# A change to a kernel

A Trainium2 kernel in Tile. Each change is traced through the code before it is run; then its result is given, and at the end why.

## The inputs

From the reference program:

~~~python
D_MODEL = 2048
BATCH = 1
SEQ = 256
DEPTH = 1
DEC_BATCH = 8
DEC_SEQ = 4
PAST_LEN = 2048
PAGE_SIZE = 128
LRU_WIDTH = D_MODEL // 2
LRU_BLOCKS = 8
LRU_BS = LRU_WIDTH // LRU_BLOCKS
LRU_C = 8.0
CONV_W = 4
GLA_HEADS = 4
GLA_DK = D_MODEL // 4 // GLA_HEADS
GLA_DV = D_MODEL // 2 // GLA_HEADS
GLA_RANK = 16
GLA_TAU = 16.0
GLA_CHUNK = 64
MLSTM_HEADS = 4
MLSTM_WIDTH = D_MODEL // 2
MLSTM_DH = MLSTM_WIDTH // MLSTM_HEADS
MLSTM_QKV_BS = 4
MLSTM_NB = MLSTM_WIDTH // MLSTM_QKV_BS
MLSTM_CHUNK = 64
D_FF = 4 * D_MODEL
N_BRANCH = 3
EPS = 1e-6
SPLIT_SIZES = (LRU_WIDTH, GLA_HEADS * GLA_DK, GLA_HEADS * GLA_DK, GLA_HEADS * GLA_DV, GLA_RANK,
               GLA_HEADS * GLA_DV, MLSTM_WIDTH, MLSTM_WIDTH, 2 * MLSTM_HEADS, N_BRANCH * D_MODEL)
D_IN = (LRU_WIDTH + 2 * GLA_HEADS * GLA_DK + 2 * GLA_HEADS * GLA_DV + GLA_RANK
        + 2 * MLSTM_WIDTH + 2 * MLSTM_HEADS + N_BRANCH * D_MODEL)
kernel_name = 'hybrid_rglru_gla_mlstm_decoder_step'
~~~

The reference program's inputs, by name, type and shape:

~~~text
x_prompt: float32 [1, 256, 2048]
x_sample: float32 [8, 4, 2048]
c_prompt: float32 [1, 2048]
c_sample: float32 [8, 2048]
state_lru_h: float32 [1, 8, 1024]
state_lru_conv: float32 [1, 8, 3, 1024]
state_gla: float32 [1, 8, 4, 128, 256]
state_mlstm_C: float32 [1, 8, 4, 256, 256]
state_mlstm_n: float32 [1, 8, 4, 256]
state_mlstm_m: float32 [1, 8, 4]
state_mlstm_conv: float32 [1, 8, 3, 1024]
w_ada: float32 [1, 2048, 12288]
b_ada: float32 [1, 12288]
g_norm1: float32 [1, 2048]
g_norm2: float32 [1, 2048]
w_in: float32 [1, 2048, 12312]
lru_conv_w: float32 [1, 4, 1024]
lru_conv_b: float32 [1, 1024]
lru_w_a: float32 [1, 8, 128, 128]
lru_b_a: float32 [1, 1024]
lru_w_x: float32 [1, 8, 128, 128]
lru_b_x: float32 [1, 1024]
lru_lam: float32 [1, 1024]
gla_w_g2: float32 [1, 16, 512]
gla_b_g: float32 [1, 512]
gla_g_norm: float32 [1, 256]
ml_conv_w: float32 [1, 4, 1024]
ml_conv_b: float32 [1, 1024]
ml_w_q: float32 [1, 256, 4, 4]
ml_w_k: float32 [1, 256, 4, 4]
ml_w_v: float32 [1, 256, 4, 4]
ml_b_if: float32 [1, 8]
ml_g_norm: float32 [1, 256]
w_br_lru: float32 [1, 1024, 2048]
w_br_gla: float32 [1, 1024, 2048]
w_br_ml: float32 [1, 1024, 2048]
w_out: float32 [1, 2048, 2048]
w_ff1: float32 [1, 2048, 8192]
w_ff2: float32 [1, 8192, 2048]
g_final: float32 [2048]
~~~

## The kernel

This version passes the check below. Parts that the changes do not touch are left out, as marked.

~~~python
# ... lines 1 to 5 stand in the diff
from concourse._compat import with_exitstack
F32 = mybir.dt.float32
F32R = mybir.dt.float32r
AF = mybir.ActivationFunctionType
ALU = mybir.AluOpType
AX = mybir.AxisListType
P = 128
D = 2048
KT = D // P
NP = 256
NB = 8
TS = 4
NS = NB * TS
N = NP + NS
EPS = 1e-6
BIG = 3.4028235e38
SH1, SC1, GT1, SH2, SC2, GT2 = range(6)
F16 = mybir.dt.float16
BF16 = mybir.dt.bfloat16
I32 = mybir.dt.int32
# ... lines 26 to 31 left out
def _offsets(spec):
    off, at = {}, 0
# ... lines 34 to 37 left out
COFF, CW = _offsets(CONSTS)
POFF, PW = _offsets(PARAMS)
B_LRU, B_Q, B_GATE, B_MX, B_MO, B_MG = 0, 2, 6, 8, 10, 12
@with_exitstack
def trunk(ctx, tc, io):
    nc = tc.nc
    PSUM = bass.MemoryType.PSUM
    V, S, G, T, Q = nc.vector, nc.scalar, nc.gpsimd, nc.tensor, nc.sync
    cp = ctx.enter_context(tc.tile_pool(name="cp", bufs=1))
    big = ctx.enter_context(tc.tile_pool(name="big", bufs=1))
    wp = ctx.enter_context(tc.tile_pool(name="wp", bufs=3))
    sp = ctx.enter_context(tc.tile_pool(name="sp", bufs=2))
    pm = ctx.enter_context(tc.tile_pool(name="pm", bufs=4, space=PSUM))
    px = ctx.enter_context(tc.tile_pool(name="px", bufs=2, space=PSUM))
    pi = ctx.enter_context(tc.tile_pool(name="pi", bufs=1, space=PSUM))
    pa = ctx.enter_context(tc.tile_pool(name="pa", bufs=1, space=PSUM))
    ring = ctx.enter_context(tc.tile_pool(name="ring", bufs=1))
    ctx.enter_context(tc.manual_schedule(engines={mybir.EngineType.SP}))
    uid = [0]
    def nm(s):
# ... lines 58 to 64 stand in the diff
        return px.tile([P, 512], F32, tag="px", name=nm("px"))
    def longp():
        return pi.tile([P, 512], F32, tag="pi", name=nm("pi"))
    def sc(shape, tag, bufs=2):
        return sp.tile(shape, F32, tag=tag, name=nm(tag), bufs=bufs)
    con = cp.tile([P, CW], F32, tag="con", name="con")
# ... lines 71 to 73 left out
    def C(n):
        a, w = COFF[n]
        return con[:, a:a + w]
    def Pm(n):
        a, w = POFF[n]
        return par[:, a:a + w]
# ... lines 80 to 85 stand in the diff
        return sp.tile([P, N], F32, tag=f"r_{n}", name=nm("row"), bufs=1)
    def t288(dt=F32):
        return sp.tile([P, N], dt, tag="t288", name=nm("t288"), bufs=5)
    def resets(t, val, one, step):
# ... lines 90 to 94 left out
        def f(h):
            T.matmul(p[:, 0:w], ident[:, 32 * h:32 * h + 1].to_broadcast([P, P]), r[:, 0:w], start=True, stop=True)
        return f
    at = {"raw": (None,), "hi": (None,), "lo": (None,), "n": 0}
    bufs = {"raw": 3, "hi": 3, "lo": 3}
    def weight_tile(kind):
        i = at[kind][at["n"] % len(at[kind])]
        dt = F32 if kind == "raw" else F32R
        if i is None:
            return wp.tile([P, 1024], dt, tag=kind, name=nm(kind), bufs=bufs[kind])
        if i == "st":
            return sp.tile([P, 1028], dt, tag="st", name=nm("st"), bufs=2)[:, 0:1024]
        return flat(slot(i, dt))[:, 0:1024]
# ... lines 108 to 114 stand in the diff
            with tc.high_priority() if ahead else nullcontext():
                raw, hi, lo = (t.rearrange("p (k m) -> p k m", k=kg) for t in weight_tiles())
                Q.dma_start(raw, w[blk, g0 + g].rearrange("p (k m) -> p k m", k=kg))
# ... lines 118 to 123 stand in the diff
                xh, xl = act(k)
                w, x = ((hi, xh), (hi, xl), (lo, xh))[i]
                pace["last"] = T.matmul(ps, w[:, kk, ms], x, start=k == k0 and i == 0, stop=k == kt - 1 and i == 2)
            if behind and g == 0:
# ... lines 128 to 134 left out
            if behind and g == 1:
                for m in range(nm_t):
                    for kk in range(kg):
                        for i in range(2):
                            with tc.issue_after(pace["last"].ins):
                                part(m, kk, i)
            for m in range(nm_t):
                for kk in range(kg):
                    for i in range(2 if behind and g == 1 else 0, 3):
                        part(m, kk, i)
# ... lines 145 to 151 stand in the diff
    def run(gen):
        for _ in gen:
            if pace["every"]:
                if pace["n"] >= 0:
                    step(pace["every"][pace["n"] % len(pace["every"])])
                pace["n"] += 1
            for g in list(side):
                with tc.high_priority(), ExitStack() as behind:
                    for e in ("last", "lo", "hi", "prod"):
                        behind.enter_context(tc.issue_after(pace[e].ins))
                    if next(g, side) is side:
                        side.remove(g)
# ... lines 164 to 168 left out
        while g in side:
# ... lines 170 to 173 left out
    S.activation(th9, ct, AF.Tanh, scale=0.5)
# ... lines 175 to 178 left out
    def words(a, i, dt):
        return a.bitcast(dt).rearrange("p (a two) -> p a two", two=2)[:, :, i]
# ... lines 181 to 188 left out
        V.tensor_tensor(out=r, in0=silc[:, 0:cols], in1=words(silc[:, 0:cols], 1, BF16), op=ALU.subtract)
        V.tensor_copy(o[:, :, 9:18], c3(words(r, 1, BF16)))
        V.tensor_tensor(out=q, in0=r, in1=words(r, 1, BF16), op=ALU.subtract)
        V.tensor_copy(o[:, :, 18:27], c3(q))
    mod = cp.tile([P, 6, KT, 9], F32, tag="mod", name="mod")
    modf = mod.rearrange("p j k c -> p (j k c)")
# ... lines 195 to 199 left out
    slots = {"ids": (None,), "n": 1, "queue": Q}
# ... lines 201 to 213 left out
            return [sp.tile([P, 1028], F32, tag="st", name=nm("st"), bufs=2)[:, 0:1024] for _ in range(2)]
# ... lines 215 to 217 left out
    def cond_product(name, load, each, cols, stat, finish, kt=KT):
# ... lines 219 to 221 left out
                acc_.append(pa.tile([P, 512], F32, tag="pa", name=nm("pa")))
# ... lines 223 to 247 left out
    high = {"ids": (None,), "n": 0}
# ... lines 249 to 254 left out
            high["xl"] = flat(big.tile([P, KT, N], F32, tag="xl", name=nm("xl")))[:, 0:4096].bitcast(F16)
# ... lines 256 to 273 left out
                acc_.append(pa.tile([P, 512], F32, tag="pa", name=nm("pa")))
# ... lines 275 to 301 left out
    def ada_finish(kind, n=8):
# ... lines 303 to 321 left out
    def ada_half(name, kind, h, parts=False):
# ... lines 323 to 357 left out
    held = []
# ... lines 359 to 375 left out
    also = {}
# ... lines 377 to 380 left out
    late = []
# ... lines 382 to 384 left out
    def visit(n=99):
        evaluate()
        for _ in range(min(n, len(held))):
            name, raw, products, end = held.pop(0)
            products(raw)
            if end:
                done.add(name)
                if name == "gt0":
                    late.append(end)
                else:
                    end()
    def step(cs):
        for c in cs:
            if c == "L":
                load_one()
            elif c == "E":
# ... lines 401 to 410 stand in the diff
        while n not in done:
            if not held:
                load_one()
            names = [u[0] for u in held]
            visit(len(names) - names[::-1].index(n) if n in names else 99)
    def sumsq(ps, x, k, s):
        if k == 0:
            S.activation(s, x, AF.Square)
            return
        sq = t288()
# ... lines 421 to 433 stand in the diff
        pace["sq"] = S.activation(sq, x, AF.Square)
        if 0 < k < KT - 4:
            G.tensor_tensor(out=s, in0=s, in1=sq, op=ALU.add)
        else:
            pair.append(sq)
        if k == KT - 1:
            with tc.issue_after(pace["last"].ins):
                for i, q in enumerate(pair):
                    T.matmul(ps[:, :N], ones, q, start=i == 0, stop=i == 4)
# ... lines 443 to 451 left out
    def rstd_of(ps):
        return inv_sqrt(row("lf"), ps[:, :N], bias=eps, scale=1.0 / D)
    def smp(a):
        return a[..., NP:N].rearrange("p k (b t) -> p k b t", b=NB)
    def split(dst_h, dst_l, src):
        n = src.shape[1]
        step = 2 if len(src.shape) == 3 else n
        for a in range(0, n, step):
            r = slice(a, min(a + step, n))
            S.activation(dst_h[:, r], src[:, r], AF.Copy)
            V.tensor_tensor(out=dst_l[:, r], in0=src[:, r], in1=dst_h[:, r].bitcast(F32), op=ALU.subtract)
# ... lines 463 to 468 left out
    xh = big.tile([P, KT, N], F32R, tag="xh", name="xh1")
    xl = big.tile([P, KT, N], F32R, tag="xl", name="xl1")
    ps = longp()
# ... lines 472 to 475 left out
    win = io["win"]
    def to_slot(dst, base):
        def f(m, p):
            S.copy(dst[:, base + m, :], p)
        return f
    slots.update(ids=(3, 4, 5, 6, 7, None, "st", "uh"), n=0)
# ... lines 482 to 495 left out
    def samples(x, r, kind, op, V=V):
        xs, h = x[:, :, NP:N], xh[:, r, NP:N]
        V.tensor_tensor(out=smp(x), in0=smp(x), in1=mod[:, kind, r, 1:9].unsqueeze(3).to_broadcast([P, 2, NB, TS]), op=op)
        V.tensor_copy(h, xs)
        return V.tensor_tensor(out=xl[:, r, NP:N], in0=xs, in1=h.bitcast(F32), op=ALU.subtract)
    def scale(k, order=None):
        def then(i):
            if order is not None:
                order[i.ins.engine] = i
            return i
        def now(e):
            return tc.issue_after(order[e].ins) if order and e in order else nullcontext()
        x, r = pair_of(k)
        A, W = mybir.EngineType.Activation, mybir.EngineType.DVE
        if order and W in order:
            samples(x, r, SC1, ALU.mult, G)
        else:
            then(samples(x, r, SC1, ALU.mult))
        for i in range(2):
            f = mod[:, SC1, k + i, 0:1]
            with now(A):
                then(S.activation(xh[:, k + i, 0:NP], x[:, i, 0:NP], AF.Copy, scale=f))
            with now(W):
                l = then(V.scalar_tensor_tensor(xl[:, k + i, 0:NP], x[:, i, 0:NP], f, xh[:, k + i, 0:NP].bitcast(F32), ALU.mult, ALU.subtract))
        return l
# ... lines 521 to 526 left out
        V.tensor_tensor(out=x[:, :, NP:N], in0=x[:, :, NP:N], in1=rs[:, NP:N].unsqueeze(1).to_broadcast([P, 2, NS]), op=ALU.mult)
# ... lines 528 to 535 left out
        def f(m, p):
            d = dst[:, base + m, :]
            V.tensor_tensor(out=d, in0=d, in1=p, op=ALU.add)
# ... lines 539 to 577 left out
    xs_, sums = [], []
    ssq, rs = row("rr"), row("lf")
    also.update(X=more_x, N=norm_part)
# ... lines 581 to 593 left out
        acc = f[:, 448:704].rearrange("p (k b t) -> p k b t", k=8, b=NB)
# ... lines 595 to 615 left out
        while not shifts or shifts[0] in side:
# ... lines 617 to 651 left out
        hb, ls2, ls4 = res
        while 0 not in final or 3 not in final:
# ... lines 654 to 661 left out
        ps = {}
# ... lines 663 to 684 left out
        st = sc([P, 8, NB], "lh0", 1)
        V.tensor_tensor(out=st, in0=aa[:, :, NP:N:TS], in1=Pm("h0").rearrange("p (k b) -> p k b", k=8), op=ALU.mult)
        V.tensor_tensor(out=thi[:, :, NP:N:TS], in0=thi[:, :, NP:N:TS], in1=st, op=ALU.add)
        V.memset(aa[:, :, NP:N:TS], 0.0)
        V.memset(aa[:, :, 0:1], 0.0)
        hh = slot(3)
# ... lines 691 to 705 left out
    blocks = [(B_Q, qk, 0), (B_Q + 1, qk, 4), (B_Q + 2, vv, 0), (B_Q + 3, vv, 4), (B_LRU, lx, 0), (B_LRU + 1, lx, 4)]
    every(". X X X NL NL NNL NNLF LL L LF L L L LF L L L LF L L L L FL L L L . FL L L L . FL L ZL FL L L . V" + 8 * " .")
    also.update(Z=lambda: slots.update(ids=(5, 6, None, 7), n=0))
# ... lines 709 to 714 left out
            banks = [misc(), misc()] + [pm.tile([P, 512], F32, tag="mm", name=nm("mm")) for _ in range(2)] if i % 2 else None
# ... lines 716 to 718 left out
                wn = sp.tile([P, 1028], F32, tag="st", name=nm("st"), bufs=2)[:, 0:512].rearrange("p (k c) -> p k c", k=KT)
                Q.dma_start(wn, io["wsm"].rearrange("p (k c) -> p k c", k=KT))
    drain("cora")
    visit()
    every("")
    slots.update(queue=G)
# ... lines 725 to 738 left out
        def f(m, p):
            th = t288()
            S.activation(th, p, AF.Tanh, scale=0.5)
            V.scalar_tensor_tensor(sg[:, base + m, :], th, 1.0, p, ALU.add, ALU.mult)
        return f
    every("L L L L V . . .")
    slots.update(ids=(6, 7, "st", None), n=0)
# ... lines 746 to 748 left out
        S.activation(tmp, p, AF.Abs, bias=bias)
# ... lines 750 to 759 left out
        V.tensor_tensor(out=dst, in0=src.unsqueeze(1).to_broadcast([P, 4, NS]), in1=C("head").unsqueeze(2).to_broadcast([P, 4, NS]), op=ALU.mult)
# ... lines 761 to 772 left out
        V.tensor_tensor(out=dst[1], in0=src, in1=dst[0].bitcast(F32), op=ALU.subtract)
# ... lines 774 to 787 left out
        V.tensor_tensor(out=dst, in0=t[0], in1=t[1], op=ALU.add)
# ... lines 789 to 795 left out
        V.tensor_tensor(out=t[:, 1], in0=r, in1=t[:, 0].bitcast(F32), op=ALU.subtract)
# ... lines 797 to 802 left out
        V.tensor_tensor(out=z[:, a], in0=z[:, a], in1=p[:, :N].unsqueeze(1).to_broadcast([P, 2, N]), op=ALU.mult)
# ... lines 804 to 810 left out
    def gla():
# ... lines 812 to 827 left out
        V.tensor_tensor(out=g_cs[:, 0:4], in0=g_cs[:, 0:4], in1=ee[:, 0:4], op=ALU.subtract)
# ... lines 829 to 838 left out
        V.tensor_tensor(out=dp, in0=csp[:, :, :, 63:64].to_broadcast([P, 4, 4, 64]), in1=csp, op=ALU.subtract)
        css, ds_ = smp(cs), smp(d_)
        V.tensor_tensor(out=ds_, in0=css[:, :, :, 3:4].to_broadcast([P, 4, NB, TS]), in1=css, op=ALU.subtract)
# ... lines 842 to 849 left out
        S.activation(d_, d_, AF.Exp, scale=TAU)
        kd = kk_[:, 0:4, :]
        V.tensor_tensor(out=kd, in0=ke, in1=d_, op=ALU.mult)
        yield
        V.tensor_tensor(out=ke, in0=ke, in1=ee[:, 4:8], op=ALU.mult)
# ... lines 855 to 876 left out
        V.tensor_tensor(out=asb, in0=p[:, P:P + NS], in1=C("slo"), op=ALU.max)
# ... lines 878 to 891 left out
        bb = flat(slot(9))
# ... lines 893 to 909 left out
                st = sp.tile([P, 1028], F32, tag="st", name=nm("st"), bufs=2)[:, 0:1024].rearrange("p (c e) -> p c e", c=4)
# ... lines 911 to 942 left out
        sq = [bb[:, h * N:h * N + N] for h in range(4)]
        rs, rhl = bb[:, 4 * N:5 * N], []
# ... lines 945 to 954 left out
            tiles[n] = sp.tile([P, 1028], F32, tag="st", name=nm("st"), bufs=2)
# ... lines 956 to 991 left out
        at = {}
# ... lines 993 to 1018 left out
        do(29, result, 2)
        do(29, result, 3)
        yield from steps(at)
        ygla.extend(y)
# ... lines 1023 to 1028 stand in the diff
                visit()
                slots.update(ids=(None,), n=0)
                every("L . V . . .", skip=5)
            if br == 0:
                gt = acc[b // 2][:, 4 * (b % 2):4 * (b % 2) + 4, :]
            elif br == 1:
# ... lines 1035 to 1041 stand in the diff
                gla_.append(beside(gla()))
            if br == 1 and b == 0:
                finish(gla_[0])
                slots.update(ids=("st",), n=0)
                silu_parts()
# ... lines 1047 to 1053 stand in the diff
                if br == 0:
                    V.scalar_tensor_tensor(a, gt[:, m, :], 1.0, p, ALU.add, ALU.mult)
                    return
# ... lines 1057 to 1067 stand in the diff
    gates_ = {}
    def gates():
        lf, gc, ar, mr, rt = (row(n) for n in ("lf", "gc", "ar", "mr", "rt"))
        one, big_ = resets(row("rr"), 0.0, 1.0, NP), None
        def gate_rows(i):
# ... lines 1073 to 1082 left out
        S.activation(rt, rt, AF.Exp, scale=-1.0)
        S.activation(rt, rt, AF.Ln, bias=1.0)
        yield
        V.tensor_tensor(out=lf, in0=lf, in1=rt, op=ALU.subtract)
        V.tensor_tensor_scan(gc, one, lf, 0.0, ALU.mult, ALU.add)
        yield
        V.tensor_tensor(out=ar, in0=ar, in1=gc, op=ALU.subtract)
# ... lines 1090 to 1093 left out
        V.tensor_tensor(out=rt[:, NP:N:TS], in0=ar[:, NP:N:TS], in1=m0, op=ALU.max)
# ... lines 1095 to 1097 left out
        V.tensor_tensor(out=gm, in0=gc, in1=mr, op=ALU.add)
# ... lines 1099 to 1104 left out
        S.activation(xr, gm, AF.Exp, scale=-1.0)
# ... lines 1106 to 1109 left out
        V.tensor_tensor(out=bt(rt[:, NP:N]), in0=bt(ar[:, NP:N]), in1=mrs[:, :, 3:4].to_broadcast([P, NB, TS]), op=ALU.subtract)
# ... lines 1111 to 1114 left out
        V.tensor_tensor(out=bt(srow[:, 2, :]), in0=m0.unsqueeze(2).to_broadcast([P, NB, TS]), in1=mrs, op=ALU.subtract)
# ... lines 1116 to 1120 left out
        V.tensor_tensor(out=srow, in0=srow, in1=eye.unsqueeze(1).to_broadcast([P, 3, NS]), op=ALU.mult)
        scol = sc([P, 3], "scol", 1)
        V.tensor_reduce(out=scol, in_=srow, axis=AX.X, op=ALU.add)
        csm = sc([P, 4, NB], "csm", 1)
        V.tensor_tensor(out=csm, in0=csr.unsqueeze(1).to_broadcast([P, 4, NB]), in1=C("hsel").unsqueeze(2).to_broadcast([P, 4, NB]), op=ALU.mult)
# ... lines 1126 to 1136 left out
        gates_.update(mr=mr, xr=xr, scol=scol, csb=csb, col=col)
# ... lines 1138 to 1144 left out
    def mlstm():
# ... lines 1146 to 1345 left out
        def update(n):
            h, q = n // 4, n % 4
            s4 = tiles[n].rearrange("p (b d e) -> p b d e", b=2, d=2)
            for i in range(2):
                b = 2 * q + i
                pu = misc().rearrange("p (d e) -> p d e", d=2)
                for d in range(2):
                    T.matmul(pu[:, d], kp[:, h, d * P:(d + 1) * P], vxs[h][:, b, :], start=True, stop=True)
                for d in range(2):
                    s = s4[:, i, d, 0:256]
                    V.scalar_tensor_tensor(s, s, csb[:, h, b:b + 1], pu[:, d], ALU.mult, ALU.add)
                s = s4[:, i, :, 256]
                V.scalar_tensor_tensor(s, s, csb[:, h, b:b + 1], pnb[:, h, :, b], ALU.mult, ALU.add)
# ... lines 1359 to 1399 left out
        def last():
# ... lines 1401 to 1427 left out
    for b in range(2):
        def ev_mo(m, p, b=b):
            S.activation(mo[:, 4 * b + m, :], p, AF.Tanh, scale=0.5)
        run(stream(win, B_MO + b, act1, KT, ev_mo))
# ... lines 1432 to 1450 stand in the diff
        bc = [P, NB, TS]
        V.tensor_tensor(out=t.rearrange("p (b t) -> p b t", b=NB), in0=z[:, NP:N].rearrange("p (b t) -> p b t", b=NB),
                        in1=mod[:, kind, k, 1:9].unsqueeze(2).to_broadcast(bc), op=ALU.mult)
        V.tensor_tensor(out=x[:, NP:N], in0=x[:, NP:N], in1=t, op=ALU.add)
    xf = []
    def scaled(b):
        x, f = (t[b // 2][:, 4 * (b % 2):4 * (b % 2) + 4, :] for t in (x2, xf))
# ... lines 1458 to 1553 stand in the diff
            if b <= 14:
                V.tensor_tensor(out=t, in0=t, in1=rs.unsqueeze(1).to_broadcast([P, b - a, N]), op=ALU.mult)
            else:
                for k in range(a, b):
# ... lines 1558 to 1582 left out
def kernel(**inputs):
# ... lines 1584 to 1586 left out
    I = {k: np.asarray(v) for k, v in inputs.items()}
    def pack(w, width=512):
        k, m = w.shape
        n = 1024 // width
        return np.ascontiguousarray(w.reshape(k // (n * P), n, P, m // width, width).transpose(3, 0, 2, 1, 4)).reshape(
            m // width, k // (n * P), P, 1024)
# ... lines 1593 to 1595 left out
    def flat(v):
        return v.reshape(v.shape[0], -1)
    wi = I["w_in"][0]
    win = np.concatenate([wi[:, 0:3072], wi[:, 3088:6160], wi[:, 6168:]], 1)
# ... lines 1600 to 1618 left out
    arrays = {
        "lst": np.ascontiguousarray(flat(fm(I["state_lru_conv"][0]))), "mst": np.ascontiguousarray(flat(fm(I["state_mlstm_conv"][0]))),
        "wg2": np.tile(np.pad(I["gla_w_g2"][0], ((8, 8), (0, 0))), (4, 1)),
        "x": np.ascontiguousarray(fm(x)), "ct": np.ascontiguousarray(fm(c)), "par": np.ascontiguousarray(par), "con": _consts(),
        "wada": np.ascontiguousarray(I["w_ada"][0].reshape(KT, P, 6, 2, 1024)[:, :, [GT1, SH2, SC2, GT2]].transpose(2, 3, 0, 1, 4)),
        "wq": np.ascontiguousarray(I["w_ada"][0].reshape(4, 4, P, 6, 4, 512)[:, :, :, [SC1, SH1]].transpose(3, 4, 0, 2, 1, 5)).reshape(2, 4, 4, P, 2048),
# ... lines 1625 to 1631 stand in the diff
    nc = _bacc.Bacc("TRN2", target_bir_lowering=False, num_devices=1, dynamic_dma_scratch_size=2048)
    io = {}
    for n, a in arrays.items():
        io[n] = nc.dram_tensor(n, a.shape, F32, kind="ExternalInput").ap()
    for n, s in OUTS.items():
        io[n] = nc.dram_tensor(n, s, F32, kind="ExternalOutput").ap()
# ... lines 1638 to 1656 left out
~~~

## The check

Each version is built for the chip and then run in the instruction-level simulator with its race detector on. The run must end, and the outputs must be finite and agree with the reference within bounds. A version can fail by a data race, a semaphore race, a deadlock, NaN or inf, wrong values, a read of memory that it has not written, or a refusal by the build. The simulator fills memory that was never written with NaN and refuses most reads of bytes that still belong to an earlier tile. Tile gives a tile its slot at its first write; tiles of one tag take their slots in the order in which the code first writes them, while other ready work may be reordered; a deadlock over slots is found when the kernel is built.

## Change 1, to the kernel above

~~~diff
--- before.py
+++ after.py
@@ -1,5 +1,5 @@
 import math
-from contextlib import ExitStack, nullcontext
+from contextlib import ExitStack, contextmanager, nullcontext
 import concourse.bass as bass
 import concourse.tile as tile
 from concourse import mybir
@@ -58,7 +58,8 @@
         uid[0] += 1
         return f"{s}_{uid[0]}"
     def slot(i, dt=F32):
-        return big.tile([P, 8, N], dt, tag=f"s{i}", name=nm(f"s{i}"))
+        shape = [P, 2, 8, N] if dt == F16 else [P, 8, N]
+        return big.tile(shape, dt, tag=f"s{i}", name=nm(f"s{i}"))
     def flat(t):
         return t.rearrange("p a n -> p (a n)")
     def misc():
@@ -80,6 +81,7 @@
     ident, eye = C("ident"), C("eye")
     ones = cp.tile([P, P], F32, tag="ones", name="ones")
     V.memset(ones, 1.0)
+    junk = con[:, 0:512].bitcast(BF16)
     eps = cp.tile([P, 1], F32, tag="eps", name="eps")
     V.memset(eps, EPS)
     def row(n):
@@ -108,7 +110,7 @@
     def weight_tiles():
         at["n"] += 1
         return [weight_tile(n) for n in ("raw", "hi", "lo")]
-    def stream(w, blk, act, kt, evac, g0=0, width=512, ahead=True, k0=0, kg=2, behind=None, banks=None):
+    def stream(w, blk, act, kt, evac, g0=0, width=512, ahead=True, k0=0, kg=2, behind=None, banks=None, on_raw=None, then=None):
         nm_t = width // P
         pss = banks or [pm.tile([P, 512], F32, tag="mm", name=nm("mm")) for _ in range(nm_t)]
         for g in range(k0 // kg, kt // kg):
@@ -118,6 +120,8 @@
                 pace["hi"] = S.activation(hi, raw, AF.Copy)
                 with tc.issue_after(behind.ins) if behind and g == 0 else nullcontext():
                     pace["lo"] = V.tensor_tensor(out=lo, in0=raw, in1=hi.bitcast(F32), op=ALU.subtract)
+            if on_raw:
+                on_raw(g, flat(raw))
             def part(m, kk, i):
                 k = kg * g + kk
                 ps, ms = pss[m][:, :N], slice(m * P, (m + 1) * P)
@@ -145,7 +149,172 @@
                 if g == kt // kg - 1:
                     with tc.high_priority():
                         evac(m, pss[m][:, :N])
-            yield
+            if then:
+                then(g)
+            yield
+    def roots_of(of):
+        q, t, u = (of[:, i:i + 1] for i in (4, 5, 6))
+        V.tensor_scalar(q.bitcast(I32), q.bitcast(I32), 0x7F000000, 1, ALU.bitwise_and, ALU.logical_shift_right)
+        V.tensor_scalar(u.bitcast(I32), q.bitcast(I32), -1, 204 << 23, ALU.mult, ALU.add)
+        V.tensor_scalar(t.bitcast(I32), q.bitcast(I32), 50 << 23, None, ALU.add)
+        return t, u
+    def power_of_two(p, n, of):
+        V.tensor_reduce(out=of[:, 4:5], in_=p[:, 0:n], axis=AX.X, op=ALU.add)
+        return roots_of(of)
+    def rows_total(of, n):
+        p = misc()
+        T.matmul(p[:, 0:n], words(ones, 1, BF16), words(of[:, 0:n], 1, BF16), start=True, stop=True)
+        return p
+    queued = {}
+    @contextmanager
+    def in_order():
+        traced = nc.cur_bb.bb.instructions
+        n = len(traced)
+        yield
+        for i in traced[n:]:
+            if i.engine in queued:
+                tc.add_manual_dep(i, queued[i.engine].name, mybir.DependencyInfo(mybir.DependencyClass.NoSync, mybir.DependencyReason.DATA),
+                                  reason="in_order")
+            if i.engine in (mybir.EngineType.PE, mybir.EngineType.Activation, mybir.EngineType.DVE):
+                queued[i.engine] = i
+    taken = {"n": 0, "of": 0}
+    def bank():
+        taken["n"] += 1
+        return longp() if taken["of"] and taken["n"] % taken["of"] == 0 else pm.tile([P, 512], F32, tag="mm", name=nm("mm"))
+    class Block:
+        def __init__(self, w, blk, width, g0=0, by_act=(0, 1, 2)):
+            self.w, self.blk, self.g0, self.by_act = w, blk, g0, by_act
+            self.nm_t, self.kg = width // P, 1024 // width
+        def scan(self, g, raw):
+            if g == 0:
+                self.of = sc([P, 8], "sums", 4)
+            pace["hi"] = S.activation(junk, raw, AF.Square, accum_out=self.of[:, g:g + 1])
+        def total(self):
+            self.p = rows_total(self.of, 4)
+        def scale(self):
+            self.t, self.u = power_of_two(self.p, 4, self.of)
+        def convert(self, g, raw, hi, lo):
+            if g in self.by_act:
+                pace["hi"] = S.activation(hi, raw, AF.Copy, scale=self.u)
+            else:
+                V.tensor_scalar(hi, raw, self.u, None, ALU.mult)
+            pace["lo"] = V.scalar_tensor_tensor(lo, raw, self.u, hi, ALU.mult, ALU.subtract)
+        def start(self, act, back, factor):
+            self.c = self.of[:, 7:8]
+            V.scalar_tensor_tensor(self.c, self.t, factor, back, ALU.mult, ALU.mult)
+            self.act = act
+            self.ps = [bank() for _ in range(self.nm_t)]
+        def multiply(self, g, hi, lo, ms, kks):
+            hi, lo = (t_.rearrange("p (k m) -> p k m", k=self.kg) for t_ in (hi, lo))
+            for m in ms:
+                for kk in kks:
+                    k = self.kg * g + kk
+                    xh, xl = self.act(k)
+                    for i, (a, x) in enumerate(((hi, xh), (hi, xl), (lo, xh))):
+                        pace["last"] = T.matmul(self.ps[m][:, :N], a[:, kk, m * P:(m + 1) * P], x, start=k == 0 and i == 0,
+                                                stop=k == 4 * self.kg - 1 and i == 2)
+    pipe = {"blocks": [], "places": [], "raws": {}, "pairs": {}, "fetched": 0, "scanned": 0, "converted": 0, "totals": 0, "scaled": 0, "at": 0,
+            "time": 0, "when": {}, "seen": {}, "before": {}, "after": {}, "once": (), "joint": 32}
+    def pipe_fetch():
+        while pipe["places"] and pipe["fetched"] < 4 * len(pipe["blocks"]):
+            i = pipe["fetched"]
+            b, raw = pipe["blocks"][i // 4], pipe["places"].pop(0)
+            Q.dma_start(raw, b.w[b.blk, b.g0 + i % 4])
+            pipe["raws"][i] = raw
+            pipe["when"][i] = pipe["time"]
+            pipe["fetched"] += 1
+    def pipe_scan(to):
+        while pipe["scanned"] <= to and pipe["when"].get(pipe["scanned"], pipe["time"]) <= pipe["time"] - 2:
+            i = pipe["scanned"]
+            pipe["blocks"][i // 4].scan(i % 4, pipe["raws"][i])
+            pipe["seen"][i] = pipe["time"]
+            pipe["scanned"] += 1
+    def pipe_total(to):
+        while pipe["totals"] < min(to + 1, len(pipe["blocks"])) and pipe["seen"].get(4 * pipe["totals"] + 3, pipe["time"]) < pipe["time"]:
+            pipe["blocks"][pipe["totals"]].total()
+            pipe["totals"] += 1
+    def pipe_scale():
+        while pipe["scaled"] < pipe["totals"]:
+            pipe["blocks"][pipe["scaled"]].scale()
+            pipe["scaled"] += 1
+    def nth(n):
+        j = n - pipe["joint"]
+        return pipe["joint"] + j // 2 + 4 * (j % 2) if 0 <= j < 8 else n
+    def pipe_convert(to, rate=2):
+        pipe_scale()
+        for n in range(pipe["converted"], min(to + 1, pipe["converted"] + rate)):
+            i = nth(n)
+            if i // 4 >= pipe["scaled"]:
+                break
+            b, g = pipe["blocks"][i // 4], i % 4
+            t = wp.tile([P, 2048], F16, tag=("hi", "lo")[n % 2], name=nm("pair"), bufs=3)
+            pipe["pairs"][i] = t[:, 0:1024], t[:, 1024:2048]
+            raw = pipe["raws"].pop(i)
+            b.convert(g, raw, *pipe["pairs"][i])
+            if all(raw is not o for o in pipe["once"]):
+                pipe["places"].append(raw)
+            pipe["converted"] += 1
+            pipe_fetch()
+    def ahead():
+        return tc.high_priority(offset=1000000)
+    def feed(count, act, evac, back, factor=1.0, joint=False, late=False):
+        if joint:
+            s = pipe["at"]
+            two = pipe["blocks"][s // 4:s // 4 + 2]
+            for g in range(4):
+                pipe["time"] += 2
+                with in_order():
+                    with ahead():
+                        for f in pipe["before"].pop(s + g, ()):
+                            f()
+                        for b in two if g == 0 else ():
+                            b.start(act, back() if callable(back) else back, factor)
+                        pipe_convert(s + 2 * g + 5)
+                        pipe_scan(s + min(2 * g + 12, 15))
+                    for kk in range(two[0].kg):
+                        for i, b in enumerate(two):
+                            b.multiply(g, *pipe["pairs"][s + 4 * i + g], range(b.nm_t), (kk,))
+                    if g == 3:
+                        with ahead():
+                            for i, b in enumerate(two):
+                                for m in range(b.nm_t):
+                                    evac(i * b.nm_t + m, b.ps[m][:, :N], b.c)
+                    for i in range(2):
+                        del pipe["pairs"][s + 4 * i + g]
+                    pipe_total((s + 2 * g + 9) // 4)
+                pipe["at"] += 2
+                yield
+        for j in range(2 if joint else 0, count):
+            for g in range(4):
+                s = pipe["at"]
+                b = pipe["blocks"][s // 4]
+                pipe["time"] += 1
+                last = late and j == count - 1 and g == 3
+                with in_order():
+                    with ahead():
+                        for f in pipe["before"].pop(s, ()):
+                            f()
+                        if g == 0:
+                            b.start(act, back() if callable(back) else back, factor)
+                        if not last:
+                            pipe_convert(s + 5)
+                            pipe_scan(s + 12)
+                    ms, kks = range(b.nm_t), range(b.kg)
+                    for m in ms:
+                        b.multiply(g, *pipe["pairs"][s], (m,), kks)
+                        if g == 3:
+                            with ahead():
+                                evac(j * b.nm_t + m, b.ps[m][:, :N], b.c)
+                    del pipe["pairs"][s]
+                    if last:
+                        with ahead():
+                            pipe_convert(s + 5)
+                            pipe_scan(s + 12)
+                    pipe_total((s + 8) // 4)
+                    for f in pipe["after"].pop(s, ()):
+                        f()
+                pipe["at"] += 1
+                yield
     pace = {"every": (), "n": 0, "last": None}
     def every(p, skip=0):
         pace.update(every=p.split(), n=-skip)
@@ -401,10 +570,10 @@
                 evaluate()
             elif c == "C":
                 with tc.issue_after(pace["hi"].ins), tc.issue_after(pace["lo"].ins):
-                    next((0 for u in held if len(u[1]) == 2 and next(u[1][1], 1) is None), 0)
-            elif c in "VF":
+                    next((0 for u in held if isinstance(u[1], tuple) and next(u[1][1], 1) is None), 0)
+            elif c in "VFW":
                 with tc.high_priority(), tc.issue_after(pace["last"].ins):
-                    visit(4 if c == "F" else 99)
+                    visit({"F": 4, "W": 1}.get(c, 99))
             elif c in also:
                 also[c]()
     def drain(n):
@@ -421,13 +590,13 @@
         pace["sq"] = S.activation(sq, x, AF.Square)
         if k < KT - 3:
             G.tensor_tensor(out=s, in0=s, in1=sq, op=ALU.add)
-            sq = s
-        elif k == KT - 3:
-            pair.append(sq)
-        elif k == KT - 2:
-            V.tensor_tensor(out=sq, in0=sq, in1=pair.pop(), op=ALU.add)
-        if k in (KT - 4, KT - 2, KT - 1):
-            pace["sum"] = T.matmul(ps[:, :N], ones, sq, start=k == KT - 4, stop=k == KT - 1)
+            return
+        pair.append(sq)
+        if k == KT - 2:
+            V.tensor_tensor(out=sq, in0=sq, in1=pair.pop(0), op=ALU.add)
+        if k == KT - 1:
+            for i, q in enumerate((s, pair.pop(0), pair.pop(0))):
+                pace["sum"] = T.matmul(ps[:, :N], ones, q, start=i == 0, stop=i == 2)
     pair = []
     def sumsq_last(ps, x, k, s):
         sq = s if k == 0 else t288()
@@ -1023,6 +1192,70 @@
     visit()
     acc = (slot(6), slot(7))
     mrg, ygla, yml, gla_ = [], [], [], []
+    pipe["blocks"] += [Block(io["wout"], i, 256) for i in range(8)]
+    for hb in range(9):
+        if hb < 8:
+            pipe["blocks"] += [Block(io["wf1"], 4 * hb + i, 256, by_act=(0,)) for i in range(4)]
+        if hb:
+            pipe["blocks"] += [Block(io["wf2"], i, 512, g0=4 * (hb - 1), by_act=(0, 2, 3)) for i in range(4)]
+    def views(t, n=2):
+        return [t[:, 1024 * i:1024 * i + 1024] for i in range(n)]
+    zof = sc([P, 16], "hs", 2)
+    def behind_last():
+        with ExitStack() as s:
+            for e in ("last", "lo", "hi"):
+                s.enter_context(tc.issue_after(pace[e].ins))
+            s.enter_context(in_order())
+            return s.pop_all()
+    def fetch_first():
+        once = [v for i in (2, 3, 5) for v in views(flat(slot(i)))]
+        pipe["once"] = once
+        pipe["places"] += once
+        pipe["time"] += 1
+        with behind_last():
+            pipe_fetch()
+    def squares_of(i, a, scale):
+        S.activation(junk[:, 0:2 * N], flat(a), AF.Square, scale=scale, accum_out=zof[:, i:i + 1])
+    def gate_then(g):
+        pipe["time"] += 1
+        with behind_last():
+            pipe_scan(g - 1)
+            if 2 <= g:
+                i = g - 2
+                squares_of(i, acc[i // 4][:, 2 * (i % 4):2 * (i % 4) + 2], 1.0)
+            if g == 6:
+                pipe_total(0)
+            if g == 7:
+                pipe_scale()
+                V.tensor_tensor(out=zof[:, 12:14], in0=Pm("mn"), in1=Pm("mn"), op=ALU.mult)
+    def weigh(g, raw):
+        pace["hi"] = S.activation(junk, raw, AF.Square, accum_out=zof[:, 8 + g:9 + g])
+    def halve_merged(k):
+        m, a, u = mrg[k // 8], acc[k // 8][:, k % 8, :], zof[:, 6:7]
+        S.activation(m[:, 0, k % 8], a, AF.Copy, scale=u)
+        V.scalar_tensor_tensor(m[:, 1, k % 8], a, u, m[:, 0, k % 8], ALU.mult, ALU.subtract)
+    def outs_then(g):
+        pipe["time"] += 1
+        with behind_last():
+            if g == 0:
+                bigx.append(flat(big.tile([P, KT, N], F32, tag="xl", name=nm("xl"))))
+                pipe["places"] += views(bigx[0], 4)
+                pipe_fetch()
+                for i in (6, 7):
+                    squares_of(i, acc[1][:, 2 * (i % 4):2 * (i % 4) + 2], 1.5)
+            pipe_scan((5, 5, 7, 7)[g])
+            if g == 2:
+                p = rows_total(zof, 14)
+                for a, b, o in ((0, 8, 14), (8, 12, 15), (12, 14, 4)):
+                    V.tensor_reduce(out=zof[:, o:o + 1], in_=p[:, a:b], axis=AX.X, op=ALU.add)
+                V.scalar_tensor_tensor(zof[:, 4:5], zof[:, 4:5], 8192.0, zof[:, 15:16], ALU.mult, ALU.mult)
+                V.tensor_tensor(out=zof[:, 4:5], in0=zof[:, 4:5], in1=zof[:, 14:15], op=ALU.add)
+                roots_of(zof)
+                for k in range(4):
+                    halve_merged(k)
+            if g == 3:
+                pipe_total(1)
+    bigx = []
     def merge(br, y, w):
         for b in range(4):
             if br == 0 and b == 2:
@@ -1035,7 +1268,8 @@
                 gt = ring.tile([P, 2048], F32, tag="ag", name=nm("ag"))[:, 0:4 * N].rearrange("p (k n) -> p k n", k=4)
             else:
                 gt = slot(4)[:, 0:4, :]
-            run(stream(win, B_MG + 4 * br + b, act1, KT, lambda m, p: S.activation(gt[:, m, :], p, AF.Tanh, scale=0.5)))
+            run(stream(win, B_MG + 4 * br + b, act1, KT, lambda m, p: S.activation(gt[:, m, :], p, AF.Tanh, scale=0.5),
+                       then=gate_then if br == 2 and b == 3 else None))
             if br == 0 and b == 0:
                 for g in (*shifts, lru_):
                     finish(g)
@@ -1047,7 +1281,7 @@
                 every("L . V . L . V . . . L . . CC CC V" + 40 * " .")
             if br == 2 and b == 0:
                 finish(ml_)
-                mrg.extend([slot(0, F32R), slot(1, F32R), slot(2, F32R), slot(3, F32R)])
+                mrg.extend([slot(0, F16), slot(1, F16)])
             def ev(m, p):
                 k = 4 * b + m
                 a = acc[k // 8][:, k % 8, :]
@@ -1057,11 +1291,8 @@
                 t = t288()
                 V.scalar_tensor_tensor(t, gt[:, m, :], 1.0, p, ALU.add, ALU.mult)
                 (V if br == 1 else G).tensor_tensor(out=a, in0=a, in1=t, op=ALU.add)
-                if br == 2:
-                    h, l = mrg[k // 8][:, k % 8, :], mrg[2 + k // 8][:, k % 8, :]
-                    S.activation(h, a, AF.Copy, scale=0.5)
-                    V.scalar_tensor_tensor(l, a, 0.5, h.bitcast(F32), ALU.mult, ALU.subtract)
-            run(stream(w, b, lambda k: (y[0][:, k, :], y[1][:, k, :]), 8, ev))
+            ramp = {"on_raw": weigh, "then": outs_then} if br == 2 and b == 3 else {"then": lambda g: fetch_first() if g == 0 else None} if br == 2 and b == 2 else {}
+            run(stream(w, b, lambda k: (y[0][:, k, :], y[1][:, k, :]), 8, ev, **ramp))
     slots.update(ids=(None, 7), n=0)
     every("L L V . . .")
     merge(0, ylru, io["wbl"])
@@ -1432,19 +1663,34 @@
     mos.append(mo)
     visit()
     slots.update(ids=(None, "st", 5), n=0)
-    every("L L . L CC CC CC CC CC CC . V . . . L L L CC CC CC CC CC CC V" + 3 * " . . . L L L V", skip=4)
+    also["S"] = lambda: slots.update(ids=(None, "st"), n=0)
+    every("L L . L CC CC CC CC CC CC . V . . . L L L CC CC CC CC CC CC V S" + 4 * " . L L . V", skip=4)
     merge(2, yml, io["wbm"])
     visit()
-    slots.update(ids=("xh", "xh", 8, 9, None, "st", 6, 7, "xh", "xh", 8, 9, "xl", "xl", None, "st"), n=0)
-    high.update(ids=(None, None, None, 0, 1, 2, 3, None), n=0)
-    every("L L . L CC LCC CC LCC CC LCC CC LCC F LCC CC LCC CC LCC CC LCC CC LF . . L L . L L . . ." + 20 * " .")
-    x2 = (slot(4), slot(5))
-    for i in range(4):
+    slots.update(ids=("xh", "xh", None, "st"), n=0)
+    high.update(ids=(None,), n=0)
+    every("L L CC CC LW CC CC LW CC CC LW CC CC LW CC CC LW CC CC LW CC CC LW CC CC W L L . L . . . ." + 20 * " .")
+    x2 = [slot(4)]
+    def more_x2(i):
+        if i == 2:
+            x2.append(slot(5))
         S.dma_start(x2[i // 2][:, 4 * (i % 2):4 * (i % 2) + 4, :], io["x"][:, 4 * i:4 * i + 4, :])
+    for i in range(2):
+        more_x2(i)
+    for i in (2, 3):
+        pipe["after"][2 * i] = [lambda i=i: more_x2(i)]
+    raw3 = [wp.tile([P, 1024], F32, tag="raw", name=nm("raw"), bufs=3) for _ in range(3)]
+    pipe["places"] += raw3
+    with in_order(), ahead():
+        pipe_fetch()
+        pipe_convert(1)
+        pipe_convert(3)
+    for g in range(1, 4):
+        pipe["before"].setdefault(g - 1, []).extend([lambda k=k: halve_merged(k) for k in range(4 * g, 4 * g + 4)])
     pss = longp()
     ssum = row("gc")
     def act_m(k):
-        return mrg[k // 8][:, k % 8, :], mrg[2 + k // 8][:, k % 8, :]
+        return mrg[k // 8][:, 0, k % 8, :], mrg[k // 8][:, 1, k % 8, :]
     def resid(x, z, kind, k):
         V.scalar_tensor_tensor(x[:, 0:NP], z[:, 0:NP], mod[:, kind, k, 0:1], x[:, 0:NP], ALU.mult, ALU.add)
         t = sc([P, NS], "rs_t", 2)
@@ -1458,96 +1704,135 @@
         for i in range(4):
             G.tensor_scalar(f[:, i, 0:NP], x[:, i, 0:NP], mod[:, SC2, 4 * b + i, 0:1], None, ALU.mult)
         G.tensor_tensor(out=smp(f), in0=smp(x), in1=mod[:, SC2, 4 * b:4 * b + 4, 1:9].unsqueeze(3).to_broadcast([P, 4, NB, TS]), op=ALU.mult)
-    for b in range(4):
-        def ev_o(m, p, b=b):
-            k = 4 * b + m
+    def ev_o(k, p, c):
+        if k % 2 == 0:
+            g = mod[:, GT1, k:k + 2, :]
+            V.tensor_scalar(g, g, c, None, ALU.mult)
+        x = x2[k // 8][:, k % 8, :]
+        resid(x, p, GT1, k)
+        if k == KT - 1:
+            with tc.high_priority(), tc.issue_after(pace["last"].ins):
+                visit(2)
+            with tc.issue_after(pace["prod"].ins):
+                sumsq(pss, x, k, ssum)
+            with tc.high_priority(), tc.issue_after(pace["sum"].ins):
+                visit()
+        else:
+            sumsq(pss, x, k, ssum)
+        if k == KT - 4:
+            S.activation(sc([P, 1], "warm", 1), ssum[:, 0:1], AF.Sqrt)
+    run(feed(6, act_m, ev_o, zof[:, 5:6], 0.5))
+    drain("sm1")
+    xof = sc([P, 8], "xs", 1)
+    for i, (kind, f) in enumerate(((SC2, 64.0), (SH2, 2.0))):
+        S.activation(t288()[:, 0:9 * KT], modf[:, 9 * KT * kind:9 * KT * (kind + 1)], AF.Square, scale=f, accum_out=xof[:, i:i + 1])
+    p = misc()
+    T.matmul(p[:, 0:2], ones, xof[:, 0:2], start=True, stop=True)
+    xback, u = power_of_two(p, 2, xof)
+    r = modf[:, 9 * KT * SH2:9 * KT * (SC2 + 1)]
+    V.tensor_scalar(r, r, u, None, ALU.mult)
+    xf.extend((slot(6), slot(7)))
+    for i in range(3):
+        scaled(i)
+    run(feed(2, act_m, lambda m, p, c: ev_o(12 + m, p, c), zof[:, 5:6], 0.5, late=True))
+    every("")
+    x16 = big.tile([P, 2, KT, N], F16, tag="xh", name="x16")
+    facc = []
+    def second_norm(k):
+        f = row(("ar", "mr", "gc")[k % 3])
+        E = V if k < 2 else G
+        h, l, sh = x16[:, 0, k, :], x16[:, 1, k, :], mod[:, SH2, k, 0:1]
+        (G if k % 4 == 3 and k < 15 else V).tensor_tensor(out=f, in0=xf[k // 8][:, k % 8, :], in1=rs, op=ALU.mult)
+        S.activation(h[:, 0:NP], f[:, 0:NP], AF.Identity, bias=sh)
+        fs = f[:, NP:N].rearrange("p (b t) -> p b t", b=NB)
+        E.tensor_tensor(out=fs, in0=fs, in1=mod[:, SH2, k, 1:9].unsqueeze(2).to_broadcast([P, NB, TS]), op=ALU.add)
+        S.activation(h[:, NP:N], f[:, NP:N], AF.Copy)
+        V.scalar_tensor_tensor(l[:, 0:NP], f[:, 0:NP], sh, h[:, 0:NP], ALU.add, ALU.subtract)
+        E.tensor_tensor(out=l[:, NP:N], in0=f[:, NP:N], in1=h[:, NP:N], op=ALU.subtract)
+    h = slot(2)
+    hx = [big.tile([P, 2, 8, N], F16, tag=f"s{i}", name=nm("hx")) for i in range(2)]
+    hof = [sc([P, 16], "hs", 2) for _ in range(2)]
+    hback = {}
+    tail = {}
+    def hidden_rows(hb):
+        of = hof[hb % 2]
+        S.activation(of[:, 8:16], of[:, 8:16], AF.Square, accum_out=of[:, 0:1])
+    def hidden_total(hb):
+        tail["p"] = misc()
+        T.matmul(tail["p"][:, 0:1], ones, hof[hb % 2][:, 0:1], start=True, stop=True)
+    def hidden_part(hb, i):
+        if i == 0:
+            hback[hb] = power_of_two(tail["p"], 1, hof[hb % 2])
+        r = slice(2 * i, 2 * i + 2)
+        hi, lo = (hx[hb % 2][:, j, r] for j in range(2))
+        S.activation(hi, h[:, r], AF.Copy, scale=hback[hb][1])
+        V.scalar_tensor_tensor(lo, h[:, r], hback[hb][1], hi, ALU.mult, ALU.subtract)
+    def ev_1(hb):
+        def ev(i, p, c):
+            r = t288()
+            S.activation(r, p, AF.Relu, scale=c)
+            S.activation(h[:, i, :], r, AF.Square, accum_out=hof[hb % 2][:, 8 + i:9 + i])
+        return ev
+    def half_resid(x, a, k):
+        G.tensor_scalar(a[:, 0:NP], a[:, 0:NP], mod[:, GT2, k, 0:1], None, ALU.mult)
+        s = a[:, NP:N].rearrange("p (b t) -> p b t", b=NB)
+        G.tensor_tensor(out=s, in0=s, in1=mod[:, GT2, k, 1:9].unsqueeze(2).to_broadcast([P, NB, TS]), op=ALU.mult)
+        G.tensor_tensor(out=x, in0=x, in1=a, op=ALU.add)
+    def ev_2(hb):
+        def ev(k, p, c):
+            a = facc[k // 8][:, k % 8, :]
+            if hb == 0:
+                S.activation(a, p, AF.Copy, scale=c)
+                return
             x = x2[k // 8][:, k % 8, :]
-            resid(x, p, GT1, k)
-            if k == KT - 1:
-                with tc.high_priority(), tc.issue_after(pace["last"].ins):
-                    visit(4)
-                with tc.issue_after(pace["prod"].ins):
-                    sumsq(pss, x, k, ssum)
-                with tc.high_priority(), tc.issue_after(pace["sum"].ins):
-                    visit()
-            else:
-                sumsq(pss, x, k, ssum)
-            if k == KT - 4:
-                S.activation(sc([P, 1], "warm", 1), ssum[:, 0:1], AF.Sqrt)
-        if b == 3:
-            drain("sm1")
-            xf.extend((slot(6), slot(7)))
-            for i in range(3):
-                scaled(i)
-        run(stream(io["wout"], b, act_m, KT, ev_o))
-    every("")
+            if hb < 7:
+                V.scalar_tensor_tensor(a, p, c, a, ALU.mult, ALU.add)
+                if hb == 6:
+                    half_resid(x, a, k)
+                return
+            if k % 4 == 0:
+                g = mod[:, GT2, k:k + 4, :]
+                V.tensor_scalar(g, g, c, None, ALU.mult)
+            resid(x, p, GT2, k)
+            sumsq_last(tail["pss"], x, k, tail["ssum"])
+            if k < KT - 4:
+                S.activation(x, x, AF.Copy, scale=Pm("gf")[:, k:k + 1])
+        return ev
+    big8, big3 = flat(slot(8)), flat(slot(3))
+    pipe["places"] += [t[:, 1024 * i:1024 * i + 1024] for t in (big8, big3) for i in range(2)]
+    assert pipe["joint"] == pipe["at"]
+    taken.update(of=5, n=0)
     scaled(3)
     rs = rstd_of(pss)
-    xh2 = big.tile([P, KT, N], F32R, tag="xh", name="xh2")
-    xl2 = big.tile([P, KT, N], F32R, tag="xl", name="xl2")
-    with tc.high_priority():
-        for k in range(KT):
-            f = row(("ar", "mr")[k % 2])
-            E = V if k < 2 else G
-            h, l, sh = xh2[:, k, :], xl2[:, k, :], mod[:, SH2, k, 0:1]
-            V.tensor_tensor(out=f, in0=xf[k // 8][:, k % 8, :], in1=rs, op=ALU.mult)
-            S.activation(h[:, 0:NP], f[:, 0:NP], AF.Identity, bias=sh)
-            fs = f[:, NP:N].rearrange("p (b t) -> p b t", b=NB)
-            E.tensor_tensor(out=fs, in0=fs, in1=mod[:, SH2, k, 1:9].unsqueeze(2).to_broadcast([P, NB, TS]), op=ALU.add)
-            S.activation(h[:, NP:N], f[:, NP:N], AF.Copy)
-            V.scalar_tensor_tensor(l[:, 0:NP], f[:, 0:NP], sh, h[:, 0:NP].bitcast(F32), ALU.add, ALU.subtract)
-            E.tensor_tensor(out=l[:, NP:N], in0=f[:, NP:N], in1=h[:, NP:N].bitcast(F32), op=ALU.subtract)
-    facc = (slot(6), slot(7))
-    pss = None
-    def ff1(hb):
-        hh, hl = slot(hb % 2, F32R), slot(2 + hb % 2, F32R)
-        for b in range(2):
-            def ev(m, p, b=b):
-                r = t288()
-                S.activation(r, p, AF.Relu)
-                G.tensor_tensor(out=r, in0=r, in1=r, op=ALU.mult)
-                i = 4 * b + m
-                split(hh[:, i, :], hl[:, i, :], r)
-            run(stream(io["wf1"], 2 * hb + b, ahead=hb + b > 0, act=lambda k: (xh2[:, k, :], xl2[:, k, :]), kt=KT, evac=ev))
-        return hh, hl
-    def ff2(hb, h):
-        for b in range(4):
-            def ev(m, p, b=b):
-                k = 4 * b + m
-                a = facc[k // 8][:, k % 8, :]
-                if hb == 0:
-                    S.copy(a, p)
-                    return
-                x = x2[k // 8][:, k % 8, :]
-                if hb < 7:
-                    V.tensor_tensor(out=a, in0=a, in1=p, op=ALU.add)
-                    if hb == 6:
-                        resid(x, a, GT2, k)
-                    return
-                resid(x, p, GT2, k)
-                sumsq_last(pss, x, k, ssum)
-                if k < KT - 4:
-                    S.activation(x, x, AF.Copy, scale=Pm("gf")[:, k:k + 1])
-            run(stream(io["wf2"], b, lambda k: (h[0][:, k, :], h[1][:, k, :]), 8, ev, g0=4 * hb))
-    h = ff1(0)
-    at.update(raw=(None, None, 8))
+    s0 = pipe["at"]
+    for i in range(4):
+        pipe["before"][s0 + i] = [lambda k=k: second_norm(k) for k in range(4 * i, 4 * i + 4)]
     slots.update(ids=(9, None, "st"), n=0)
-    high.update(ids=(None,))
-    every("E L . L . L . . C C C C C C C C C C C C V . .")
-    for hb in range(8):
-        hn = ff1(hb + 1) if hb < 7 else None
-        if hb == 6:
+    every("E L . . L . . L . . C . . C . . C . . C . . C . . C . . C . . C . . C . . C . . C . . C . V . .")
+    for hb in range(9):
+        if hb < 8:
+            run(feed(4, lambda k: (x16[:, 0, k, :], x16[:, 1, k, :]), ev_1(hb), xback, joint=hb == 0))
+            s = pipe["at"]
+            at_ = pipe["after"]
+            with in_order(), ahead():
+                hidden_rows(hb)
+            at_.setdefault(s, []).append(lambda hb=hb: hidden_total(hb))
+            for i in range(4):
+                at_.setdefault(s + 1 + 2 * i, []).append(lambda hb=hb, i=i: hidden_part(hb, i))
+        if hb == 1:
+            facc.extend((slot(6), slot(7)))
+        if hb == 7:
             drain("gt1")
-        if hb == 7:
-            pss = longp()
-            ssum = row("gc")
-        ff2(hb, h)
-        h = hn
+        if hb == 8:
+            tail.update(pss=pa.tile([P, 512], F32, tag="pa", name=nm("pa")), ssum=row("gc"))
+        if hb:
+            x = hx[(hb - 1) % 2]
+            run(feed(4, lambda k, x=x: (x[:, 0, k, :], x[:, 1, k, :]), ev_2(hb - 1), lambda hb=hb: hback[hb - 1][0]))
     with tc.issue_after(pace["sq"].ins):
         for k in range(12, 14):
             x = x2[1][:, k - 8, :]
             S.activation(x, x, AF.Copy, scale=Pm("gf")[:, k:k + 1])
-    rs = rstd_of(pss)
+    rs = rstd_of(tail["pss"])
     for i, (a, b) in enumerate(((0, 1), (1, 3), (3, 6), (6, 8), (8, 11), (11, 14), (14, 16))):
         t = x2[a // 8][:, a % 8:(b - 1) % 8 + 1, :]
         with tc.high_priority():
@@ -1625,7 +1910,7 @@
         "win": pack(win), "wsm": np.ascontiguousarray(wsm.reshape(KT, P, 32).transpose(1, 0, 2)).reshape(P, 512),
         "lruw": np.ascontiguousarray(np.concatenate([I["lru_w_a"][0], I["lru_w_x"][0]], 0).transpose(1, 0, 2)).reshape(P, 2048),
         "wbl": pack(I["w_br_lru"][0]), "wbg": pack(I["w_br_gla"][0]), "wbm": pack(I["w_br_ml"][0]),
-        "wout": pack(I["w_out"][0]), "wf1": pack(I["w_ff1"][0]), "wf2": pack(I["w_ff2"][0]),
+        "wout": pack(I["w_out"][0], 256), "wf1": pack(I["w_ff1"][0], 256), "wf2": pack(I["w_ff2"][0]),
         "gla": np.ascontiguousarray(I["state_gla"][0].reshape(2, 4, 4, P, 256).transpose(2, 0, 3, 1, 4)).reshape(8, P, 1024),
         "mC": np.ascontiguousarray(mC.reshape(4, 2, 4, 2, P, 257).transpose(2, 0, 4, 1, 3, 5)).reshape(16, P, 1028),
     }
~~~

### Trace

1. Hunks, in order.
- Import of `contextmanager`.
- `slot`: an F16 tile becomes `[P, 2, 8, N]` under the same tag.
- `junk`: the first 512 words of `con`, viewed as 1024 BF16.
- `stream`: new `on_raw` and `then` callbacks.
- New `roots_of`, `rows_total` (a px bank), `in_order`, `bank`, `Block` ("sums", 4 slots), the `pipe_*` functions (wp tags "hi"/"lo" as `[P, 2048]` F16) and `feed`.
- `step`: letter "W".
- `sumsq`: its matmuls move to the last k.
- Before `merge`: the list of blocks, `zof` ("hs", `[P, 16]`), `fetch_first`, `gate_then`, `weigh`, `outs_then`.
- `merge`: `mrg` shrinks to two F16 slots; callbacks at br 2, b 2 and b 3.
- Output projection and feed-forward rewritten on `feed`; `x16` on tag "xh", `hx` on s0/s1, `hof` on "hs".
- Host: `wout` and `wf1` packed at width 256.

2. Sizes. `[P, 2, 8, 288]` F16 is 2·8·288·2 = 9216 bytes per partition, and `[P, 8, 288]` F32 is 8·288·4 = 9216. A pair `[P, 2048]` F16 is 4096 bytes, the same as `[P, 1024]` F32. `x16` is 2·16·288·2 = 18432, equal to `[P, 16, 288]` F32. The tags do not grow.

3. `junk` overwrites constants. Is one of them read afterwards? The first junk write is a scan in br 2, b 3, after `finish(ml_)`. The layout `CONSTS` is left out. `rows_total` uses `ones`, a separate tile. No finding rests on this.

4. Packing. `wout` at width 256: n = 4, 2048/(4·128) = 4 groups, 8 blocks. `wf1`: 32 blocks, which `4 * hb + i` covers for hb 0..7. `wf2` stays at 512: 8192/256 = 32 groups, and `g0=4*(hb-1)` with `i % 4` covers 0..31. The indices fit.

5. Pair ring. `pipe_convert(s + 5)` leaves s..s+5 live: six pairs, three "hi" and three "lo". Converting n needs pair n-6 released, whose multiply was traced at the preceding step. The bounds agree.

6. The joint section: does a pair exist when it is popped? `joint` is 32 and eight wout blocks give 32 items. n = 32..39 maps to 32, 36, 33, 37, 34, 38, 35, 39. Six once-only places plus four of xl plus three of raw make 13, so from item 6 on seven places recirculate. At converted 33 (s = 27), item 39 is fetched; it is scanned at s = 29, totalled at 30, scaled at 31. At s = 31 the late `pipe_convert(36)` makes n = 33 and 34, at rate 2. Joint g = 0 makes 35, 36 and needs items 32 and 36 (n = 32, 33). g = 1 makes 37, 38 and needs n = 34, 35. g = 2 makes 39; block 10 is not yet scaled, so it breaks there. g = 3 needs n = 38, 39, and converts 40, 41 after block 10's total in g = 2. Step 40 finds its pair. The `KeyError` suspected here does not occur.

7. PSUM. Joint blocks take 2 + 2 pm banks of 4. `taken.update(of=5, n=0)` makes each fifth bank the pi bank, whose earlier `pss` is read by `rstd_of(pss)`, traced before the next `longp()`. Closed by trace order.

8. `pipe["once"]` places lie in slots 2, 3 and 5. Items 0..3 are converted before `run(feed(6, ...))`, items 4 and 5 at s = 0; slot 5 is first written for x2 in `pipe["after"][4]`. Slot 3 is reused for `big3` much later. These reuses follow their readers.

9. `zof`: who writes columns 0..13 before `rows_total(zof, 14)` reads them? It is a fresh tile from `sc([P, 16], "hs", 2)`, with no memset.
- Columns 0..5: `gate_then`, i = g - 2 for g = 2..7. The gate stream has KT = 16, kg = 2, so g = 0..7.
- Columns 6, 7: `for i in (6, 7)` in `outs_then` at g = 0.
- Columns 12, 13: the `Pm("mn")` product at g = 7.
- Columns 8..11: `accum_out=zof[:, 8 + g:9 + g]` in `weigh`.

10. Running that stream by hand. The call is `run(stream(w, b, ..., 8, ev, **ramp))`, kt = 8 and default kg = 2, so `for g in range(k0 // kg, kt // kg)` gives g = 0, 1, 2, 3. Each trip: fetch raw, convert, `on_raw(g, flat(raw))`, the parts, then `then(g)`, `yield`.
- g = 0: column 8 written; `outs_then(0)` writes 6, 7.
- g = 1: column 9 written.
- g = 2: column 10 written; then `outs_then(2)` runs `p = rows_total(zof, 14)`.
- g = 3: column 11 written, after that read in the trace.

At g = 2 column 11 has no writer.

11. Does a line close this? `rows_total` takes `words(of[:, 0:n], 1, BF16)` with n = 14, so column 11 is an operand of the matmul. The result is used: `(8, 12, 15)` reduces `p[:, 8:12]` into column 15, which multiplies column 4 and goes through `roots_of(zof)` to the scale `u` in `halve_merged`. `on_raw` is not called ahead of its own trip, and high priority or `in_order` cannot move a write before an earlier-traced read of the same bytes, since that is a tracked write-after-read. Could lookahead hide in an omitted line? The loop head, the DMA, the conversion, the `on_raw` call and the `then` call are all printed, in that order; lines 128 to 134 come after `on_raw` within the same trip. Nothing fills column 11 at g = 2.

12. Is an earlier uninitialised read met? Block 0's `of[:, 0:4]`: scans at gate g = 1..4 write items 0..3, one per trip; `pipe_total(0)` at g = 6 finds `seen[3]` older than `time`. Written in full. `roots_of` writes q before t and u read it.

13. Remaining: in `hidden_rows`, columns 8..15 of `hof` are written by eight `ev_1` evacuations before the read. `xof` columns 0 and 1 are written before their matmul. `sumsq` keeps s and two squares as its three terms. These hold.

14. Weighing: a PE read of `zof` column 11 before its write is certain on every schedule. The simulator meets it as a never-written read, and if it let it through, the NaN fill would spread into the scale. The `junk` layout is undecided and met later or not at all. The forecast is a failure by reading unwritten memory, with NaN as the alternative label.

Verdict before the run: it reads memory that it has not written, or goes out of bounds (chance of passing: 7 in 100).

### Result

The version read memory that it had not written, or went out of bounds.

~~~text
RuntimeError: Attempt to read data for sbuf tensor hs_449_3407 (id: 332) accessed memory that's partially uninitialized
~~~

## Trying a fix

Steps 9 to 11 found this fault. Tensor hs_449_3407 (id: 332) carries the "hs" tag of `zof`; `rows_total(zof, 14)` at g == 2 reads column 11 before `weigh(3)` writes it. The total and the scale that follows belong in the g == 3 callback.

~~~diff
--- before.py
+++ after.py
@@ -1245,5 +1245,5 @@
                     squares_of(i, acc[1][:, 2 * (i % 4):2 * (i % 4) + 2], 1.5)
             pipe_scan((5, 5, 7, 7)[g])
-            if g == 2:
+            if g == 3:
                 p = rows_total(zof, 14)
                 for a, b, o in ((0, 8, 14), (8, 12, 15), (12, 14, 4)):
~~~

All fourteen columns now have writers before the total, and every consumer of columns 5 and 6 is traced after g == 3. The total of block 1 now follows in the same callback, so two px banks are taken in a row; the first is read at once, and px has two. Remaining risks are constants under `junk` whose later readers are left out, and a slot or ordering fault further on that the first error hid. Chance of passing: 83 in 100.

The patched version passed the check.

The run confirms the cause and shows no second fault; it was not run on a chip. The patch cures the fault and keeps the whole change. The total and `halve_merged` 0 to 3 are now traced behind the last trip's products. Tracing the total in `weigh`, once column 11 is written, should also do. In the forecast, "traced after g == 3" is false: those four calls read column 6 inside that trip's callback.

## Why change 1 failed

A never-written byte may as a rule not be read by a plain matmul; that rule is the check's. Before the change nothing here needed it: `ev` scaled with the constant 0.5, with no total over columns. A chip could be harmed (not run): stale bytes in column 11 enter column 15, which scales one term of the bound behind `u` in `halve_merged`, while the fourth weight group is left out.

The trace in hindsight. The verdict before the run was right; steps 9 to 11 decided it, by listing the writers of all 14 columns and running g = 0..3.

Three side statements are off. Step 6: "from item 6 on seven places recirculate" holds only until the four views of `big8` and `big3` join before the joint section; from there eleven do. Its conclusion stands. Step 13: "keeps s and two squares as its three terms"; the terms are s, the sum of the squares for k = 13 and 14, and the square for k = 15. Step 14: "the NaN fill would spread into the scale"; column 4 would be NaN, but `roots_of` masks its bits with `0x7F000000` and shifts them right by one, which makes 0x3F800000 of any NaN, so `u` would be a finite power of two, though a wrong one.

Step 3 left the `junk` layout open, since `CONSTS` is left out. The patched version keeps `junk` and passes, so that doubt produced no failure in the simulator.

To carry over. When a change fills one tile column by column from loop callbacks and reduces the whole range in another callback, write down the trip that writes each column and compare the last with the trip of the read; where they are the same trip, compare the order of the callbacks within it.
